# A change to a kernel

A Trainium2 kernel in Tile. Each change is traced through the code before it is run; then its result is given, and at the end why.

## The inputs

From the reference program:

~~~python
D_MODEL = 2048
BATCH = 1
SEQ = 256
DEPTH = 2
DEC_BATCH = 1
DEC_SEQ = 32
PAST_LEN = 256
CHUNK = 64
Q_BLOCK = 128
N_MIXERS = 2
N_RG = (DEPTH + 1) // 2
N_ATTN = DEPTH // 2
D_RNN = D_MODEL
RG_BLOCKS = 16
RG_BLK = D_RNN // RG_BLOCKS
RG_CONV_W = 4
RG_C = 8.0
N_HEADS = 8
HEAD_DIM = D_MODEL // (2 * N_HEADS)
D_ATT = 2 * N_HEADS * HEAD_DIM
D_FF = 5632
FFN_CONV_W = 3
EPS = 1e-6
NEG_INF = -1e30
kernel_name = "hybrid_rglru_diffattn_convffn_stream_step"
_drawn_inputs = setup_inputs
def setup_inputs(seed: int = 0) -> dict:
    key = jax.random.key(seed)
    ks = jax.random.split(key, 32)
    f32 = jnp.float32
    nrm = lambda k, shape, s: jax.random.normal(k, shape, f32) * s
    u_lam = jax.random.uniform(ks[13], (N_RG, D_RNN), f32, minval=0.9, maxval=0.999)
    return {
        "x_prompt": nrm(ks[0], (BATCH, SEQ, D_MODEL), 1.0),
        "x_sample": nrm(ks[1], (DEC_BATCH, DEC_SEQ, D_MODEL), 1.0),
        "state_rglru_conv": nrm(ks[2], (N_RG, DEC_BATCH, RG_CONV_W - 1, D_RNN), 1.0),
        "state_rglru_h": nrm(ks[3], (N_RG, DEC_BATCH, D_RNN), 0.5),
        "cache_attn_k": nrm(ks[4], (N_ATTN, DEC_BATCH, PAST_LEN, 2 * N_HEADS, HEAD_DIM), 1.0),
        "cache_attn_v": nrm(ks[5], (N_ATTN, DEC_BATCH, PAST_LEN, N_HEADS, 2 * HEAD_DIM), 1.0),
        "state_ffn_conv": nrm(ks[6], (DEPTH, DEC_BATCH, FFN_CONV_W - 1, 2 * D_FF), 1.0),
        "rg_norm": 1.0 + nrm(ks[7], (N_RG, D_MODEL), 0.02),
        "rg_w_in": nrm(ks[8], (N_RG, D_MODEL, 2 * D_RNN), D_MODEL ** -0.5),
        "rg_conv_w": nrm(ks[9], (N_RG, RG_CONV_W, D_RNN), RG_CONV_W ** -0.5),
        "rg_conv_b": nrm(ks[10], (N_RG, D_RNN), 0.01),
        "rg_gate_w": nrm(ks[11], (N_RG, RG_BLOCKS, RG_BLK, 2 * RG_BLK), RG_BLK ** -0.5),
        "rg_gate_b": nrm(ks[12], (N_RG, RG_BLOCKS, 2 * RG_BLK), 0.01),
        "rg_log_lambda": jnp.log(u_lam) - jnp.log1p(-u_lam),
        "rg_w_out": nrm(ks[14], (N_RG, D_RNN, D_MODEL), D_RNN ** -0.5),
        "at_norm": 1.0 + nrm(ks[15], (N_ATTN, D_MODEL), 0.02),
        "at_w_qkv": nrm(ks[16], (N_ATTN, D_MODEL, 3 * D_ATT), D_MODEL ** -0.5),
        "at_lambda": nrm(ks[17], (N_ATTN, 4, HEAD_DIM), 0.1),
        "at_subln": 1.0 + nrm(ks[18], (N_ATTN, 2 * HEAD_DIM), 0.02),
        "at_w_out": nrm(ks[19], (N_ATTN, D_ATT, D_MODEL), D_ATT ** -0.5),
        "ffn_norm": 1.0 + nrm(ks[20], (DEPTH, D_MODEL), 0.02),
        "ffn_w_up": nrm(ks[21], (DEPTH, D_MODEL, 2 * D_FF), D_MODEL ** -0.5),
        "ffn_conv_w": nrm(ks[22], (DEPTH, FFN_CONV_W, 2 * D_FF), FFN_CONV_W ** -0.5),
        "ffn_conv_b": nrm(ks[23], (DEPTH, 2 * D_FF), 0.01),
        "ffn_w_down": nrm(ks[24], (DEPTH, D_FF, D_MODEL), D_FF ** -0.5),
        "final_norm": 1.0 + nrm(ks[25], (D_MODEL,), 0.02),
    }
def setup_inputs(seed=0):
    import zlib
    import numpy as np
    out = dict(_drawn_inputs(seed))
    spreads = {}
    factors = {'rg_gate_b': 8.0,
     'at_norm': 2.732,
     'at_subln': 5.736,
     'ffn_conv_b': 4.666,
     'final_norm': 2.722}
    for name, (base, spread) in spreads.items():
        noise = np.random.default_rng([zlib.crc32(name.encode()), seed]).standard_normal(out[name].shape)
        drawn = base * np.exp(spread * noise) if base else spread * noise
        out[name] = __import__('jax').numpy.asarray(drawn.astype(out[name].dtype))
    for name, factor in factors.items():
        out[name] = (out[name] * factor).astype(out[name].dtype)
    return out
~~~

## The kernel

This version passes the check below.

~~~python
import math
from contextlib import ExitStack
import numpy as np
import concourse.bacc as bacc
import concourse.bass as bass
import concourse.tile as tile
from concourse import bass_utils, mybir
from concourse.masks import make_identity
F32 = mybir.dt.float32
F32R = mybir.dt.float32r
I32 = mybir.dt.int32
AF = mybir.ActivationFunctionType
OP = mybir.AluOpType
AX = mybir.AxisListType
P = 128
D = 2048
NS, NP = 32, 256
T = NS + NP
KC = D // P
DFF = 5632
NF = DFF // P
HALF = NF // 2
NH = 8
EPS = 1e-6
NEG = -1e30
LAM0 = 0.8 - 0.6 * math.exp(-0.3 * 1)
SCALE = 128.0 ** -0.5
REC_W = 296
REC_N = 292
REC_P = 36
UP_W = 292
UP_N = 290
UP_P = 34
RG_COLS = {}
FF_COLS = {}
def _cols(table, parts):
    off = 0
    for name, n in parts:
        table[name] = (off, n)
        off += n
    return off
N_RG = _cols(RG_COLS, [("norm", KC), ("cw", 4 * KC), ("cb", KC), ("gb", 2 * KC), ("ll", KC),
                       ("h0", KC), ("hist", 3 * KC), ("an", KC), ("sub", 2), ("fin", KC)])
N_FF = _cols(FF_COLS, [("n0", KC), ("n1", KC)]
             + [(f"{k}{l}", n * 2 * NF) for l in range(2) for k, n in (("w", 3), ("b", 1), ("h", 2))])
class Stream:
    def __init__(self):
        self.units = []
        self.pending = []
        self.done = set()
        self.seq = 0
    def at(self, due, fn):
        self.pending.append((due, self.seq, fn))
        self.seq += 1
    def chain(self, base, *stages):
        if stages:
            lag, fn = stages[0]
            def run():
                fn()
                self.chain(base, *stages[1:])
            self.at(base + lag, run)
    def run_due(self, now):
        while True:
            ready = [e for e in self.pending if e[0] <= now]
            if not ready:
                return
            e = min(ready, key=lambda a: (a[0], a[1]))
            self.pending.remove(e)
            e[2]()
    def force(self, keys):
        while any(k not in self.done for k in keys):
            e = min(self.pending, key=lambda a: (a[0], a[1]))
            self.pending.remove(e)
            e[2]()
def trunk(ctx, tc, d, prefetch=5, ahead=3):
    nc = tc.nc
    S = Stream()
    const = ctx.enter_context(tc.tile_pool(name="const", bufs=1))
    main = ctx.enter_context(tc.tile_pool(name="main", bufs=1))
    wpool = ctx.enter_context(tc.tile_pool(name="wpool", bufs=4))
    com = ctx.enter_context(tc.tile_pool(name="com", bufs=2))
    pacc = ctx.enter_context(tc.tile_pool(name="pacc", bufs=4, space=bass.MemoryType.PSUM))
    psS = ctx.enter_context(tc.tile_pool(name="psS", bufs=1, space=bass.MemoryType.PSUM))
    psA = ctx.enter_context(tc.tile_pool(name="psA", bufs=2, space=bass.MemoryType.PSUM))
    x = [main.tile([P, T], F32, tag=f"x{c}", name=f"x{c}") for c in range(KC)]
    xh = [main.tile([P, T], F32R, tag=f"xh{c}", name=f"xh{c}") for c in range(KC)]
    xl = [main.tile([P, T], F32R, tag=f"xl{c}", name=f"xl{c}") for c in range(KC)]
    Hh = [main.tile([P, T], F32R, tag=f"Hh{c}", name=f"Hh{c}") for c in range(KC)]
    Hl = [main.tile([P, T], F32R, tag=f"Hl{c}", name=f"Hl{c}") for c in range(KC)]
    crg = const.tile([P, N_RG], F32, tag="crg", name="crg")
    cff = const.tile([P, N_FF], F32, tag="cff", name="cff")
    ones = const.tile([P, P], F32, tag="ones", name="ones")
    ident = const.tile([P, P], F32, tag="ident", name="ident")
    lam = const.tile([P, 4], F32, tag="lam", name="lam")
    spc = const.tile([P, 6, KC], F32, tag="spc", name="spc")
    subc = const.tile([P, 2], F32, tag="subc", name="subc")
    st_conv = const.tile([P, KC, 2, 3], F32, tag="st_conv", name="st_conv")
    st_h = const.tile([P, KC, 2], F32, tag="st_h", name="st_h")
    st_ff = const.tile([P, 2 * NF, 2, 2], F32, tag="st_ff", name="st_ff")
    def rg(name, i, n=1):
        o = RG_COLS[name][0] + i
        return crg[:, o:o + n]
    def ff(name, i, n=1):
        o = FF_COLS[name][0] + i
        return cff[:, o:o + n]
    def r32(t):
        return t.bitcast(F32)
    def split(hi, lo, src):
        nc.scalar.activation(hi, src, AF.Copy)
        nc.vector.tensor_sub(lo, src, r32(hi))
    def norm_hi(c, gcol):
        nc.scalar.activation(xh[c], x[c], AF.Copy, scale=gcol)
    def norm_lo(c, gcol, key):
        nc.vector.scalar_tensor_tensor(xl[c], x[c], gcol, r32(xh[c]), op0=OP.mult, op1=OP.subtract)
        S.done.add((key, c))
    acc_box = {}
    def norm_sq(c):
        sq = com.tile([P, T], F32, tag="sq", name="sq", bufs=3)
        nc.scalar.activation(sq, x[c], AF.Square)
        if c == 0:
            acc_box["a"] = com.tile([P, T], F32, tag="ssq", name="ssq", bufs=1)
            nc.gpsimd.tensor_copy(acc_box["a"], sq)
        elif c == KC - 1:
            acc_box["b"] = sq
        else:
            nc.gpsimd.tensor_add(acc_box["a"], acc_box["a"], sq)
    def rsqrt_steps(total, n, tag, bufs):
        v = com.tile([P, T], F32, tag="nv", name="nv", bufs=1)
        z = com.tile([P, T], F32, tag="nz", name="nz", bufs=1)
        y = com.tile([P, T], F32, tag=tag, name=tag, bufs=bufs)
        def guess():
            nc.vector.tensor_scalar(v, total, 1.0 / n, EPS, op0=OP.mult, op1=OP.add)
            nc.vector.tensor_scalar(y.bitcast(I32), v.bitcast(I32), -0.5, float(0x5F3759DF),
                                    op0=OP.mult, op1=OP.add)
        def cubic():
            nc.vector.tensor_mul(z, y, y)
            nc.vector.tensor_mul(z, z, v)
            nc.vector.scalar_tensor_tensor(z, z, -10.0 / 3.0, z, op0=OP.add, op1=OP.mult)
            nc.vector.scalar_tensor_tensor(y, z, 5.0, y, op0=OP.add, op1=OP.mult)
        def newton():
            nc.vector.tensor_mul(z, y, y)
            nc.vector.scalar_tensor_tensor(z, z, -0.5 * (3.0 / 8.0) ** 3, v, op0=OP.mult, op1=OP.mult)
            nc.vector.scalar_tensor_tensor(y, z, 1.5 * 3.0 / 8.0, y, op0=OP.add, op1=OP.mult)
        return y, guess, cubic, newton
    def rsqrt_row(total, n, tag, bufs):
        y, *steps = rsqrt_steps(total, n, tag, bufs)
        for f in steps:
            f()
        return y
    rb_box = {}
    def norm_row(key):
        ps = psA.tile([P, 512], F32, tag="A", name="ssq_ps")
        nc.tensor.matmul(ps[:, :T], ones, acc_box["a"], start=True, stop=False)
        nc.tensor.matmul(ps[:, :T], ones, acc_box["b"], start=False, stop=True)
        rb_box["r"] = rsqrt_row(ps[:, :T], D, "rb", 1)
        S.done.add((key, "r"))
    def evac_scaled(dst, ps, key):
        S.force([(key, "r")])
        nc.vector.tensor_mul(dst, ps, rb_box["r"][:, :ps.shape[-1]])
    def tile_units(src, m, k0, cuts, hi, lo, need, done, bank=None):
        st = {"ps": None, "bank": bank}
        out = []
        n = sum(cuts)
        a = 0
        for w in cuts:
            ks = list(range(a, a + w))
            out.append(dict(src=src[m, :, (k0 + a) * P:(k0 + a + w) * P], ks=ks, hi=hi, lo=lo, st=st,
                            first=a == 0, last=a + w == n, need=[need(k) for k in ks], done=done,
                            pre=None))
            a += w
        return out
    def phase(tiles, group):
        out = []
        head, rest = tiles[:group], tiles[group:]
        for i in range(max(len(t) for t in head)):
            for t in head:
                if i < len(t):
                    out.append(t[i])
        for t in rest:
            out += t
        S.units += out
        return out
    def residual_done(m, gcol, key, final):
        def done(i, ps):
            def s1():
                nc.vector.tensor_add(x[m], x[m], ps[:, :T])
                if final is None:
                    return
                if final:
                    norm_sq(m)
                    nc.scalar.activation(x[m], x[m], AF.Copy, scale=gcol)
                    S.done.add((key, m))
                    return
                norm_hi(m, gcol)
                norm_sq(m)
                S.at(i + 2, lambda: norm_lo(m, gcol, key))
            S.at(i + 1, s1)
            if final is not None and m == KC - 1:
                S.at(i + 3, lambda: norm_row(key))
        return done
    rgp_cm = tc.tile_pool(name="rgp", bufs=2)
    rgp = rgp_cm.__enter__()
    pools = {"rg": (rgp_cm, rgp)}
    recbuf = [rgp.tile([P, REC_W], F32, tag=f"rec{i}", name=f"rec{i}", bufs=1) for i in range(2)]
    lamb = rgp.tile([P, 4, P], F32, tag="lamb", name="lamb", bufs=1)
    rgs = {}
    gws = {}
    def gate_weights_load(n):
        raw = rgp.tile([P, 256], F32, tag="gwr", name="gwr")
        nc.sync.dma_start(raw, d["w_gate"][n])
        gws[n] = raw
    def gate_weights_split(n):
        hi = rgp.tile([P, 256], F32R, tag="gwh", name="gwh")
        lo = rgp.tile([P, 256], F32R, tag="gwl", name="gwl")
        split(hi, lo, gws[n])
        gws[n] = (hi, lo)
    def rec_done(n):
        def done(i, ps):
            buf = recbuf[n % 2]
            e = rgs[n] = {}
            k = n % 2
            def s1():
                gate_weights_load(n)
                nc.gpsimd.tensor_copy(buf[:, 0:3], rg("hist", 3 * n, 3))
                S.force([("n0", "r")])
                rb = rb_box["r"]
                nc.vector.tensor_mul(buf[:, 3:35], ps[:, 0:NS], rb[:, 0:NS])
                nc.vector.tensor_mul(buf[:, 39:295], ps[:, NS:T], rb[:, NS:T])
                e["xc"] = rgp.tile([P, REC_N], F32, tag="xc", name="xc", bufs=4)
                nc.scalar.activation(e["xc"], buf[:, 0:REC_N], AF.Identity,
                                     scale=rg("cw", n), bias=rg("cb", n))
                nc.gpsimd.tensor_copy(st_conv[:, n, 0, :], buf[:, 292:295])
                nc.gpsimd.tensor_copy(st_conv[:, n, 1, :], buf[:, 32:35])
            def s2():
                for t in range(1, 4):
                    nc.vector.scalar_tensor_tensor(e["xc"], buf[:, t:t + REC_N], rg("cw", t * KC + n),
                                                   e["xc"], op0=OP.mult, op1=OP.add)
            def s3():
                e["h"] = rgp.tile([P, REC_N], F32R, tag="xch", name="xch")
                nc.scalar.activation(e["h"], e["xc"], AF.Copy)
                gate_weights_split(n)
            def s4():
                e["l"] = rgp.tile([P, REC_N], F32R, tag="xcl", name="xcl")
                nc.vector.tensor_sub(e["l"], e["xc"], r32(e["h"]))
            def s6():
                gp = psS.tile([P, 2, 512], F32, tag="S", name="gate_ps")
                e["gp"] = gp
                wh, wl = gws[n]
                for j in range(2):
                    c0 = j * P
                    o = gp[:, j, :REC_N]
                    nc.tensor.matmul(o, wh[:, c0:c0 + P], e["h"], start=True, stop=False)
                    nc.tensor.matmul(o, wh[:, c0:c0 + P], e["l"], start=False, stop=False)
                    nc.tensor.matmul(o, wl[:, c0:c0 + P], e["h"], start=False, stop=True)
            def s7():
                gp = e["gp"]
                r = rgp.tile([P, REC_N], F32, tag="r", name="r", bufs=2)
                e["i"] = rgp.tile([P, REC_N], F32, tag="ip", name="ip", bufs=4)
                nc.scalar.activation(r, gp[:, 0, :REC_N], AF.Sigmoid, bias=rg("gb", 2 * n))
                nc.scalar.activation(e["i"], gp[:, 1, :REC_N], AF.Sigmoid, bias=rg("gb", 2 * n + 1))
                e["t"] = rgp.tile([P, REC_N], F32, tag="t", name="t", bufs=4)
                nc.scalar.activation(e["t"], r, AF.Tanh, scale=spc[:, 0, n:n + 1])
                e["q"] = rgp.tile([P, REC_N], F32, tag="q", name="q", bufs=2)
                nc.scalar.activation(e["q"], e["t"], AF.Copy, bias=1.0)
                nc.gpsimd.tensor_mul(e["i"], e["i"], e["xc"])
            def s8():
                nc.vector.reciprocal(e["q"], e["q"])
                nc.gpsimd.tensor_mul(e["i"], e["i"], e["q"])
            def s9():
                e["a"] = rgp.tile([P, REC_N], F32, tag="a", name="a", bufs=4)
                nc.scalar.activation(e["a"], e["q"], AF.Copy, scale=2.0, bias=-1.0)
            stages = [(1, s1), (2, s2), (3, s3), (4, s4), (6, s6), (7, s7), (8, s8), (9, s9)]
            if k == 1:
                def s10():
                    for q in (n - 1, n):
                        u = rgs[q]
                        nc.scalar.activation(u["t"], u["t"], AF.Sqrt, scale=4.0)
                        nc.gpsimd.tensor_mul(u["i"], u["i"], u["t"])
                def s11(q):
                    def f():
                        u = rgs[q]
                        u["hs"] = rgp.tile([P, T], F32, tag="hs", name="hs", bufs=4)
                        nc.vector.tensor_tensor_scan(u["hs"][:, 0:NS], u["a"][:, 0:NS], u["i"][:, 0:NS],
                                                     rg("h0", q), op0=OP.mult, op1=OP.add)
                        nc.vector.tensor_tensor_scan(u["hs"][:, NS:T], u["a"][:, REC_P:REC_N],
                                                     u["i"][:, REC_P:REC_N], 0.0,
                                                     op0=OP.mult, op1=OP.add)
                        nc.gpsimd.tensor_copy(st_h[:, q, :], u["hs"][:, NS - 1:T:NP])
                        S.done.add(("hs", q))
                    return f
                stages += [(10, s10), (11, s11(n - 1)), (12, s11(n))]
            S.chain(i, *stages)
        return done
    def gate_done(n):
        def done(i, ps):
            e = {}
            k = n % 2
            def s1():
                e["y"] = rgp.tile([P, T], F32, tag="y", name="y", bufs=4)
                evac_scaled(e["y"], ps[:, :T], "n0")
            def s2():
                nc.scalar.activation(e["y"], e["y"], AF.Gelu_apprx_tanh)
            def s3():
                S.force([("hs", n)])
                nc.gpsimd.tensor_mul(e["y"], e["y"], rgs[n]["hs"])
            def s4():
                nc.scalar.activation(Hh[n], e["y"], AF.Copy)
            def s5():
                nc.vector.tensor_sub(Hl[n], e["y"], r32(Hh[n]))
                S.done.add(("H0", n))
            w = 0 if k else 2
            S.chain(i, (1, s1), (2 + w, s2), (3 + w, s3), (4 + w, s4), (5 + w, s5))
        return done
    ffx = {}
    def up_done(l, half, j, branch, pair):
        def done(i, ps):
            f = branch * NF + half * HALF + j
            key = f"n{2 * l + 1}"
            def s1():
                buf = pair.setdefault(("buf", branch), ffx["buf"][ffx["n"] % 3])
                ffx["n"] += 1
                nc.gpsimd.tensor_copy(buf[:, 0:2], ff(f"h{l}", 2 * f, 2))
                S.force([(key, "r")])
                rb = rb_box["r"]
                nc.vector.tensor_mul(buf[:, 2:34], ps[:, 0:NS], rb[:, 0:NS])
                nc.vector.tensor_mul(buf[:, 36:292], ps[:, NS:T], rb[:, NS:T])
                c = pair[branch] = ffx["pool"].tile([P, UP_N], F32, tag=f"c{branch}", name="c")
                nc.scalar.activation(c, buf[:, 0:UP_N], AF.Identity,
                                     scale=ff(f"w{l}", f), bias=ff(f"b{l}", f))
                nc.gpsimd.tensor_copy(st_ff[:, f, 0, :], buf[:, 290:292])
                nc.gpsimd.tensor_copy(st_ff[:, f, 1, :], buf[:, 32:34])
            def s2():
                c, buf = pair[branch], pair[("buf", branch)]
                for t in range(1, 3):
                    nc.vector.scalar_tensor_tensor(c, buf[:, t:t + UP_N], ff(f"w{l}", t * 2 * NF + f), c,
                                                   op0=OP.mult, op1=OP.add)
            def s3():
                nc.scalar.activation(pair[0], pair[0], AF.Gelu_apprx_tanh)
            def s3b():
                h = pair["h"] = ffx["pool"].tile([P, T], F32, tag="h", name="h")
                g, u = pair[0], pair[1]
                nc.vector.tensor_mul(h[:, 0:NS], g[:, 0:NS], u[:, 0:NS])
                nc.vector.tensor_mul(h[:, NS:T], g[:, UP_P:UP_N], u[:, UP_P:UP_N])
                nc.scalar.activation(ffx["h"][j], h, AF.Copy)
            def s4():
                nc.vector.tensor_sub(ffx["l"][j], pair["h"], r32(ffx["h"][j]))
                S.done.add((("up", l, half), j))
            if branch == 0:
                S.chain(i, (1, s1), (2, s2), (3, s3))
            else:
                S.chain(i, (1, s1), (2, s2), (3, s3b), (4, s4))
        return done
    at = {}
    def head_cache_load(h):
        p = at["pool"]
        kr = p.tile([P, 2, NP], F32, tag="kr", name="kr", bufs=1)
        vr = p.tile([P, 2, NP], F32, tag="vr", name="vr", bufs=1)
        nc.sync.dma_start(kr, d["cache_k"][h])
        nc.sync.dma_start(vr, d["cache_v"][h])
        at[("cr", h)] = (kr, vr)
    def head_cache_split(h, nm):
        p = at["pool"]
        w = T if nm == "k" else NP
        hi = p.tile([P, 2, w], F32R, tag=f"c{nm}h", name="ch", bufs=1)
        lo = p.tile([P, 2, w], F32R, tag=f"c{nm}l", name="cl", bufs=1)
        split(hi[:, :, 0:NP], lo[:, :, 0:NP], at[("cr", h)][nm == "v"])
        at[("c" + nm, h)] = (hi, lo)
    def qk_done(h, which, j):
        def done(i, ps):
            e = {}
            def s1():
                if which == "q" and j == 0:
                    head_cache_load(h)
                p = at["pool"]
                e["f"] = p.tile([P, T], F32, tag="qkf", name="qkf", bufs=3)
                evac_scaled(e["f"], ps[:, :T], "n2")
                e["h"] = p.tile([P, T], F32R, tag=f"{which}h{j}", name="qkh", bufs=1)
                nc.scalar.activation(e["h"], e["f"], AF.Copy)
            def s2():
                p = at["pool"]
                e["l"] = p.tile([P, T], F32R, tag=f"{which}l{j}", name="qkl", bufs=1)
                nc.vector.tensor_sub(e["l"], e["f"], r32(e["h"]))
                at[(which, h, j)] = (e["h"], e["l"])
                if which == "k":
                    ckh, ckl = at[("ck", h)]
                    nc.scalar.activation(ckh[:, j, NP:T], e["f"][:, 0:NS], AF.Copy)
                    nc.vector.tensor_sub(ckl[:, j, NP:T], e["f"][:, 0:NS], r32(ckh)[:, j, NP:T])
                if which == "q" and j == 1:
                    head_cache_split(h, "k")
            S.chain(i, (1, s1), (2, s2))
            if which == "k":
                S.at(i + 3, lambda: nc.sync.dma_start(d["o_k"][2 * h + j], e["f"]))
                if j == 1:
                    lags = (5, 6, 8, 11, 12) if h < NH - 1 else (4, 5, 6, 8, 9)
                    S.chain(i, *[(t, lambda f=f: f(h)) for t, f in
                                 zip(lags, (scores, softmax, combine, probs_t, probs_lo))])
                    S.at(i + 3, lambda: head_cache_split(h, "v"))
        return done
    def mm3(o, a, b, start=True, stop=True):
        (ah, al), (bh, bl) = a, b
        nc.tensor.matmul(o, ah, bh, start=start, stop=False)
        nc.tensor.matmul(o, ah, bl, start=False, stop=False)
        nc.tensor.matmul(o, al, bh, start=False, stop=stop)
    def cut(pair, *sl):
        return tuple(t[sl] for t in pair)
    def scores(h):
        al = slice(None)
        sp = psS.tile([P, 2, 512], F32, tag="S", name="sc_ps")
        at[("sp", h)] = sp
        at[("ss", h)] = []
        for j in range(2):
            q, k = at[("q", h, j)], at[("k", h, j)]
            mm3(sp[:, j, 0:128], cut(q, al, slice(32, 160)), cut(k, al, slice(32, 160)))
            mm3(sp[:, j, 128:384], cut(q, al, slice(160, 288)), cut(k, al, slice(32, 288)))
            ss = psA.tile([P, 512], F32, tag="A", name="ss_ps")
            ck = cut(at[("ck", h)], al, j)
            mm3(ss[:, 0:T], cut(q, al, slice(0, 128)), ck)
            at[("ss", h)].append(ss)
        nc.vector.memset(sp[0:64, :, 64:128], NEG)
        nc.vector.memset(sp[0:64, :, 320:384], NEG)
    def softmax(h):
        p = at["pool"]
        sp, ss = at[("sp", h)], at[("ss", h)]
        mx = p.tile([P, 6], F32, tag="mx", name="mx")
        sm = p.tile([P, 6], F32, tag="sm", name="sm")
        mxs = p.tile([P, 2], F32, tag="mxs", name="mxs")
        sms = p.tile([P, 2], F32, tag="sms", name="sms")
        nc.vector.tensor_reduce(mx[:, 0:2], sp[:, :, 0:128], axis=AX.X, op=OP.max)
        nc.vector.tensor_reduce(mx[:, 2:4], sp[:, :, 128:384], axis=AX.X, op=OP.max)
        nc.vector.tensor_scalar(mx[:, 0:4], mx[:, 0:4], -SCALE, None, op0=OP.mult)
        for j in range(2):
            nc.vector.tensor_reduce(mxs[0:NS, j:j + 1], ss[j][0:NS, 0:T], axis=AX.X, op=OP.max)
        nc.vector.tensor_scalar(mxs[0:NS], mxs[0:NS], -SCALE, None, op0=OP.mult)
        pp = p.tile([P, 2, 384], F32, tag="pp", name="pp", bufs=1)
        pps = p.tile([P, 2, T], F32, tag="pps", name="pps", bufs=1)
        for b, (lo, hi) in enumerate(((0, 128), (128, 384))):
            for j in range(2):
                c = 2 * b + j
                nc.scalar.activation(pp[:, j, lo:hi], sp[:, j, lo:hi], AF.Exp, scale=SCALE,
                                     bias=mx[:, c:c + 1], accum_out=sm[:, c:c + 1])
        for j in range(2):
            nc.scalar.activation(pps[0:NS, j, :], ss[j][0:NS, 0:T], AF.Exp, scale=SCALE,
                                 bias=mxs[0:NS, j:j + 1], accum_out=sms[0:NS, j:j + 1])
        at[("p", h)] = (pp, pps, sm, sms)
    def combine(h):
        pp, pps, sm, sms = at[("p", h)]
        nc.vector.reciprocal(sm[:, 0:4], sm[:, 0:4])
        nc.vector.reciprocal(sms[0:NS], sms[0:NS])
        for c in (1, 3):
            nc.vector.tensor_scalar(sm[:, c:c + 1], sm[:, c:c + 1], lam[:, 3:4], None, op0=OP.mult)
        nc.vector.tensor_scalar(sms[0:NS, 1:2], sms[0:NS, 1:2], lam[0:NS, 3:4], None, op0=OP.mult)
        for b, (lo, hi) in enumerate(((0, 128), (128, 384))):
            nc.vector.tensor_scalar(pp[:, 0, lo:hi], pp[:, 0, lo:hi], sm[:, 2 * b:2 * b + 1], None,
                                    op0=OP.mult)
            nc.vector.scalar_tensor_tensor(pp[:, 0, lo:hi], pp[:, 1, lo:hi], sm[:, 2 * b + 1:2 * b + 2],
                                           pp[:, 0, lo:hi], op0=OP.mult, op1=OP.add)
        nc.vector.tensor_scalar(pps[0:NS, 0, :], pps[0:NS, 0, :], sms[0:NS, 0:1], None, op0=OP.mult)
        nc.vector.scalar_tensor_tensor(pps[0:NS, 0, :], pps[0:NS, 1, :], sms[0:NS, 1:2],
                                       pps[0:NS, 0, :], op0=OP.mult, op1=OP.add)
    def probs_t(h):
        p = at["pool"]
        pp, pps = at[("p", h)][:2]
        tp = psA.tile([P, 512], F32, tag="A", name="pt_ps")
        for b in range(2):
            nc.tensor.transpose(tp[:, 32 * b:32 * b + 32], pps[0:NS, 0, 128 * b:128 * b + 128],
                                ident[0:NS, 0:NS])
        for b in range(3):
            nc.tensor.transpose(tp[:, 64 + 128 * b:192 + 128 * b], pp[:, 0, 128 * b:128 * b + 128], ident)
        nc.tensor.transpose(tp[0:NS, 448:480], pps[0:NS, 0, 256:288], ident[0:NS, 0:NS])
        hi = p.tile([P, 480], F32R, tag="pth", name="pth", bufs=1)
        lo = p.tile([P, 480], F32R, tag="ptl", name="ptl", bufs=1)
        nc.scalar.activation(hi[:, 0:448], tp[:, 0:448], AF.Copy)
        nc.scalar.activation(hi[0:NS, 448:480], tp[0:NS, 448:480], AF.Copy)
        at[("pt", h)] = (hi, lo, tp)
    def probs_lo(h):
        hi, lo, tp = at[("pt", h)]
        nc.vector.tensor_sub(lo[:, 0:448], tp[:, 0:448], r32(hi)[:, 0:448])
        nc.vector.tensor_sub(lo[0:NS, 448:480], tp[0:NS, 448:480], r32(hi)[0:NS, 448:480])
        S.done.add(("pt", h))
    def v_done(h, e_):
        def done(i, ps):
            def s1():
                f = at["pool"].tile([P, T], F32, tag="vf", name="vf")
                evac_scaled(f, ps[:, :T], "n2")
                at[("vf", h, e_)] = f
            def s2():
                p = at["pool"]
                tp = psS.tile([P, 2, 512], F32, tag="S", name="vt_ps")
                for z in range(2):
                    f = at[("vf", h, z)]
                    nc.tensor.transpose(tp[:, 0, 128 * z:128 * z + 128], f[:, 32:160], ident)
                    nc.tensor.transpose(tp[:, 0, 256 + 128 * z:384 + 128 * z], f[:, 160:288], ident)
                    nc.tensor.transpose(tp[0:NS, 1, 128 * z:128 * z + 128], f[:, 0:32], ident)
                vh, vl = (p.tile([P, 512], F32R, tag="vp" + z, name="vp", bufs=1) for z in "hl")
                sh, sl = (p.tile([P, 256], F32R, tag="vs" + z, name="vs", bufs=1) for z in "hl")
                nc.scalar.activation(vh, tp[:, 0, :], AF.Copy)
                nc.scalar.activation(sh[0:NS], tp[0:NS, 1, 0:256], AF.Copy)
                nc.vector.tensor_sub(vl, tp[:, 0, :], r32(vh))
                nc.vector.tensor_sub(sl[0:NS], tp[0:NS, 1, 0:256], r32(sh)[0:NS])
                at[("v", h)] = (vh, vl)
                at[("vs", h)] = (sh, sl)
            S.at(i + 1, s1)
            S.at(i + 3, lambda: nc.sync.dma_start(d["o_v"][2 * h + e_], at[("vf", h, e_)]))
            if e_ == 1:
                lags = (4, 9, 11) if h < NH - 1 else (2, 6, 7)
                S.chain(i, (lags[0], s2), (lags[1], lambda: av(h)), (lags[2], lambda: subln(h, i + lags[2])))
        return done
    def av(h):
        S.force([("pt", h)])
        p = at["pool"]
        pt = at[("pt", h)][:2]
        cv = at[("cv", h)]
        al = slice(None)
        at[("o", h)] = []
        sqs = []
        for e_ in range(2):
            c = slice(128 * e_, 128 * e_ + 128)
            o = psA.tile([P, 512], F32, tag="A", name="o_ps")
            v0 = cut(at[("v", h)], al, slice(128 * e_, 128 * e_ + 128))
            v1 = cut(at[("v", h)], al, slice(256 + 128 * e_, 384 + 128 * e_))
            vs = cut(at[("vs", h)], slice(0, NS), c)
            mm3(o[:, 0:32], cut(cv, al, 0, c), cut(pt, al, slice(0, 32)), stop=False)
            mm3(o[:, 0:32], cut(cv, al, 1, c), cut(pt, al, slice(32, 64)), start=False, stop=False)
            mm3(o[:, 0:32], vs, cut(pt, slice(0, NS), slice(448, 480)), start=False)
            mm3(o[:, 32:288], v0, cut(pt, al, slice(64, 320)), stop=False)
            mm3(o[:, 160:288], v1, cut(pt, al, slice(320, 448)), start=False)
            sq = p.tile([P, T], F32, tag="osq", name="osq")
            nc.scalar.activation(sq, o[:, :T], AF.Square)
            os_ = p.tile([P, T], F32, tag="os", name="os")
            nc.scalar.activation(os_, o[:, :T], AF.Copy, scale=subc[:, e_:e_ + 1])
            at[("o", h)].append(os_)
            sqs.append(sq)
        nc.gpsimd.tensor_add(sqs[0], sqs[0], sqs[1])
        at[("osq", h)] = sqs[0]
    def subln(h, now):
        ps = psA.tile([P, 512], F32, tag="A", name="osq_ps")
        nc.tensor.matmul(ps[:, :T], ones, at[("osq", h)], start=True, stop=True)
        r, *steps = rsqrt_steps(ps[:, :T], 256, "ro", 1)
        def out():
            for e_ in range(2):
                nc.vector.tensor_mul(at[("o", h)][e_], at[("o", h)][e_], r)
                nc.scalar.activation(Hh[2 * h + e_], at[("o", h)][e_], AF.Copy)
        def out_lo():
            for e_ in range(2):
                c = 2 * h + e_
                nc.vector.tensor_sub(Hl[c], at[("o", h)][e_], r32(Hh[c]))
                S.done.add(("H1", c))
        steps += [out, out_lo]
        steps[0]()
        lags = (1, 2, 4, 5) if h < NH - 1 else (0, 0, 0, 0)
        S.chain(now, *zip(lags, steps[1:]))
    def need_of(key):
        return lambda k: (key, k)
    order = [("r", 0), ("r", 1), ("g", 0), ("g", 1), ("r", 2), ("r", 3)]
    for n in range(4, KC, 2):
        order += [("r", n), ("r", n + 1), ("g", n - 2), ("g", n - 1)]
    order += [("g", KC - 2), ("g", KC - 1)]
    tiles = [tile_units(d["w_in"], n + (KC if w == "r" else 0), 0, [8, 8] if (w, n) != ("r", 0) else [2, 2, 4, 8], xh, xl, need_of("n0"),
                        rec_done(n) if w == "r" else gate_done(n)) for w, n in order]
    S.units += tiles[0][:2]
    tiles[0] = tiles[0][2:]
    phase(tiles, 4)
    def open_pool(name, old):
        def f():
            if old:
                cm = pools.pop(old)[0]
                cm.__exit__(None, None, None)
            cm = tc.tile_pool(name=name, bufs=2)
            pools[name] = (cm, cm.__enter__())
        return f
    phase([tile_units(d["w_rg_out"], m, 0, [8, 8], Hh, Hl, need_of("H0"),
                           residual_done(m, ff("n0", m), "n1", False)) for m in range(KC)], 4)
    def ffn(l, nkey_next, gnext, final, old):
        name = f"ffn{l}"
        def begin():
            open_pool(name, old)()
            p = pools[name][1]
            ffx["pool"] = p
            ffx["n"] = 0
            ffx["h"] = Hh + [p.tile([P, T], F32R, tag=f"Hh{c}", name="Hhx", bufs=1) for c in range(KC, HALF)]
            ffx["l"] = Hl + [p.tile([P, T], F32R, tag=f"Hl{c}", name="Hlx", bufs=1) for c in range(KC, HALF)]
            ffx["buf"] = [p.tile([P, UP_W], F32, tag=f"up{c}", name=f"up{c}", bufs=1) for c in range(3)]
            for b in ffx["buf"]:
                nc.gpsimd.memset(b[:, 34:36], 0.0)
        for half in range(2):
            tiles = []
            for j in range(HALF):
                pair = {}
                for br in range(2):
                    m = br * NF + half * HALF + j
                    tiles.append(tile_units(d[f"w_up{l}"], m, 0, [8, 8], xh, xl, need_of(f"n{2 * l + 1}"),
                                            up_done(l, half, j, br, pair)))
            us = phase(tiles, 4 if half == 0 else 1)
            if half == 0:
                us[0]["pre"] = begin
            hi, lo = LazyList(ffx, "h"), LazyList(ffx, "l")
            phase([tile_units(d[f"w_dn{l}"], m, half * HALF, [8, 7, 7], hi, lo, need_of(("up", l, half)),
                              residual_done(m, gnext(m), nkey_next, None if half == 0 else final))
                   for m in range(KC)], 4)
    class LazyList:
        def __init__(self, box, key):
            self.box, self.key = box, key
        def __getitem__(self, i):
            return self.box[self.key][i]
    ffn(0, "n2", lambda m: rg("an", m), False, "rg")
    def attn_begin():
        nc.scalar.dma_start(d["o_ffn0"], st_ff.rearrange("p f s r -> p (f s r)"))
        open_pool("attn", "ffn0")()
        at["pool"] = pools["attn"][1]
    tiles = []
    for h in range(NH):
        for w, base in (("q", 0), ("k", KC)):
            for j in range(2):
                tiles.append(tile_units(d["w_qkv"], base + 2 * h + j, 0, [8, 8], xh, xl, need_of("n2"),
                                        qk_done(h, w, j)))
        for e_ in range(2):
            tiles.append(tile_units(d["w_qkv"], 2 * KC + 2 * h + e_, 0, [8, 8], xh, xl, need_of("n2"),
                                    v_done(h, e_)))
    ua = phase(tiles, 4)
    ua[0]["pre"] = attn_begin
    phase([tile_units(d["w_at_out"], m, 0, [8, 6, 2] if m < 6 else [8, 8], Hh, Hl, need_of("H1"),
                      residual_done(m, ff("n1", m), "n3", False), m - 4 if m in (4, 5) else None)
           for m in range(KC)], 6)
    ffn(1, "n4", lambda m: rg("fin", m), True, "attn")
    S.at(len(S.units) - 3 * KC + 8,
         lambda: nc.sync.dma_start(d["o_ffn1"], st_ff.rearrange("p f s r -> p (f s r)")))
    units = S.units
    def load(u):
        u["raw"] = wpool.tile([P, 1024], F32, tag="wr", name="wr", bufs=4)
        n = len(u["ks"]) * P
        nc.sync.dma_start(u["raw"][:, :n], u["src"])
    def cut_hi(u):
        n = len(u["ks"]) * P
        u["wh"] = wpool.tile([P, 1024], F32R, tag="wh", name="wh")
        nc.scalar.activation(u["wh"][:, :n], u["raw"][:, :n], AF.Copy)
    def cut_lo(u):
        n = len(u["ks"]) * P
        u["wl"] = wpool.tile([P, 1024], F32R, tag="wl", name="wl")
        nc.vector.tensor_sub(u["wl"][:, :n], u["raw"][:, :n], r32(u["wh"])[:, :n])
    def cutw(u):
        cut_hi(u)
        cut_lo(u)
    nc.vector.memset(ones, 1.0)
    for b in recbuf:
        nc.gpsimd.memset(b, 0.0)
    def load_x(a, b):
        for c in range(a, b):
            nc.sync.dma_start(x[c], d["x"][c])
    def split_x(a, b):
        for c in range(a, b):
            norm_hi(c, rg("norm", c))
            norm_lo(c, rg("norm", c), "n0")
    def square_x(a, b):
        for c in range(a, b):
            norm_sq(c)
    nc.sync.dma_start(crg, d["p_rg"])
    for i, (a, b) in enumerate(((0, 2), (2, 4), (4, 8))):
        load(units[i])
        load_x(a, b)
    load(units[3])
    load_x(8, 12)
    load(units[4])
    load_x(12, KC)
    make_identity(nc, ident)
    for i, (a, b) in enumerate(((0, 2), (2, 4), (4, 8))):
        cutw(units[i])
        split_x(a, b)
    cutw(units[3])
    def side_loads():
        nc.sync.dma_start(cff, d["p_ff"])
        nc.sync.dma_start(lamb, d["p_lam"].partition_broadcast(P))
    def coef():
        l = rg("ll", 0, KC)
        o, e, s, s2, q, _ = (spc[:, i, :] for i in range(6))
        nc.scalar.activation(e, l, AF.Abs)
        nc.scalar.activation(e, e, AF.Exp, scale=-1.0)
        nc.vector.tensor_scalar(s, e, 2.0, None, op0=OP.add)
        nc.vector.reciprocal(s, s)
        nc.vector.tensor_mul(s, s, e)
        nc.vector.tensor_mul(s2, s, s)
        nc.vector.memset(q, 1.0 / 17)
        for k in range(7, -1, -1):
            nc.vector.tensor_mul(q, q, s2)
            nc.vector.tensor_scalar(q, q, 1.0 / (2 * k + 1), None, op0=OP.add)
        nc.vector.tensor_mul(q, q, s)
        nc.vector.tensor_scalar(o, l, -1.0, 0.0, op0=OP.mult, op1=OP.max)
        nc.vector.scalar_tensor_tensor(o, q, 2.0, o, op0=OP.mult, op1=OP.add)
        nc.vector.tensor_scalar(o, o, 4.0, None, op0=OP.mult)
    def lam_setup():
        pr = lamb[:, 0:4:2, :]
        nc.vector.tensor_mul(pr, lamb[:, 0:4:2, :], lamb[:, 1:4:2, :])
        nc.vector.tensor_reduce(lam[:, 0:2], pr, axis=AX.X, op=OP.add)
        nc.scalar.activation(lam[:, 0:2], lam[:, 0:2], AF.Exp)
        nc.vector.tensor_sub(lam[:, 2:3], lam[:, 1:2], lam[:, 0:1])
        nc.vector.tensor_scalar(lam[:, 3:4], lam[:, 2:3], -LAM0, None, op0=OP.add)
        nc.vector.tensor_scalar(subc, rg("sub", 0, 2), 1.0 - LAM0, None, op0=OP.mult)
    S.at(1, lambda: split_x(8, 12))
    S.at(2, lambda: split_x(12, KC))
    S.at(2, lambda: square_x(0, 8))
    S.at(3, lambda: square_x(8, KC))
    S.at(7, lambda: norm_row("n0"))
    S.at(9, coef)
    S.at(12, side_loads)
    S.at(40, lam_setup)
    rg_end = 64 + 14
    def rg_states():
        nc.scalar.dma_start(d["o_conv"], st_conv.rearrange("p c s r -> p (c s r)"))
        nc.scalar.dma_start(d["o_h"], st_h.rearrange("p c s -> p (c s)"))
    S.at(rg_end, rg_states)
    spare = {}
    dma_ptr, cut_ptr = 5, 4
    for i, u in enumerate(units):
        while dma_ptr < len(units) and dma_ptr <= i + prefetch:
            load(units[dma_ptr])
            dma_ptr += 1
        cuts = units[cut_ptr:i + ahead + 1]
        cut_ptr += len(cuts)
        for c in cuts:
            cut_hi(c)
        S.run_due(i)
        for c in cuts:
            cut_lo(c)
        if u["pre"]:
            u["pre"]()
        S.force(u["need"])
        if u["first"]:
            bank = u["st"]["bank"]
            if bank is None:
                u["st"]["ps"] = pacc.tile([P, 512], F32, tag="acc", name="acc")
            else:
                if bank == 0:
                    spare["ps"] = psS.tile([P, 2, 512], F32, tag="S", name="spare")
                u["st"]["ps"] = spare["ps"][:, bank, :]
        ps = u["st"]["ps"]
        nk = len(u["ks"])
        for z, k in enumerate(u["ks"]):
            o = ps[:, :T]
            wh, wl = u["wh"][:, z * P:(z + 1) * P], u["wl"][:, z * P:(z + 1) * P]
            h, lo = u["hi"][k], u["lo"][k]
            nc.tensor.matmul(o, wh, h, start=u["first"] and z == 0, stop=False)
            nc.tensor.matmul(o, wh, lo, start=False, stop=False)
            nc.tensor.matmul(o, wl, h, start=False, stop=u["last"] and z == nk - 1)
        if u["last"]:
            u["done"](i, ps)
    S.run_due(10 ** 9)
    rb = rb_box["r"]
    for c in range(KC):
        eng = nc.gpsimd if c % 3 == 2 else nc.vector
        eng.tensor_mul(x[c], x[c], rb)
        nc.sync.dma_start(d["y"][c], x[c])
    for cm, _ in list(pools.values())[::-1]:
        cm.__exit__(None, None, None)
def build(arrays, outs):
    nc = bacc.Bacc("TRN2", target_bir_lowering=False, num_devices=1)
    d = {}
    for k, a in arrays.items():
        d[k] = nc.dram_tensor(k, a.shape, mybir.dt.from_np(a.dtype), kind="ExternalInput").ap()
    for k, s in outs.items():
        d[k] = nc.dram_tensor(k, s, F32, kind="ExternalOutput").ap()
    with tile.TileContext(nc) as tc, ExitStack() as ctx:
        with tc.manual_schedule():
            trunk(ctx, tc, d)
    nc.finalize()
    return nc
def vec(a):
    a = a.reshape(-1, a.shape[-1] // P, P)
    return a.transpose(2, 0, 1).reshape(P, -1)
def rows(a):
    a = a.reshape(a.shape[0], -1, P)
    return a.transpose(2, 1, 0).reshape(P, -1)
def weight(a):
    k, m = a.shape
    return np.ascontiguousarray(
        a.reshape(k // P, P, m // P, P).transpose(2, 1, 0, 3)).reshape(m // P, P, k)
def kernel(x_prompt, x_sample, state_rglru_conv, state_rglru_h, cache_attn_k, cache_attn_v,
           state_ffn_conv, rg_norm, rg_w_in, rg_conv_w, rg_conv_b, rg_gate_w, rg_gate_b,
           rg_log_lambda, rg_w_out, at_norm, at_w_qkv, at_lambda, at_subln, at_w_out,
           ffn_norm, ffn_w_up, ffn_conv_w, ffn_conv_b, ffn_w_down, final_norm):
    g = {k: np.asarray(v) for k, v in locals().items()}
    a = {}
    xt = np.concatenate([g["x_sample"][0], g["x_prompt"][0]], axis=0)
    a["x"] = np.ascontiguousarray(xt.T).reshape(KC, P, T)
    a["p_rg"] = np.ascontiguousarray(np.concatenate([
        vec(g["rg_norm"]), vec(g["rg_conv_w"][0]), vec(g["rg_conv_b"]),
        rows(g["rg_gate_b"][0].reshape(KC, 2, P).transpose(1, 0, 2).reshape(2, D)),
        vec(g["rg_log_lambda"]), vec(g["state_rglru_h"][0]), rows(g["state_rglru_conv"][0, 0]),
        vec(g["at_norm"]), vec(g["at_subln"]), vec(g["final_norm"][None])], axis=1))
    parts = [vec(g["ffn_norm"][0:1]), vec(g["ffn_norm"][1:2])]
    for l in range(2):
        parts += [vec(g["ffn_conv_w"][l]), vec(g["ffn_conv_b"][l:l + 1]), rows(g["state_ffn_conv"][l, 0])]
    a["p_ff"] = np.ascontiguousarray(np.concatenate(parts, axis=1))
    a["p_lam"] = np.ascontiguousarray(g["at_lambda"][0])
    a["w_gate"] = np.ascontiguousarray(g["rg_gate_w"][0])
    a["w_in"] = weight(g["rg_w_in"][0])
    a["w_rg_out"] = weight(g["rg_w_out"][0])
    a["w_qkv"] = weight(g["at_w_qkv"][0])
    a["w_at_out"] = weight(g["at_w_out"][0])
    for l in range(2):
        a[f"w_up{l}"] = weight(g["ffn_w_up"][l])
        a[f"w_dn{l}"] = weight(g["ffn_w_down"][l])
    a["cache_k"] = np.ascontiguousarray(
        g["cache_attn_k"][0, 0].reshape(NP, NH, 2, P).transpose(1, 3, 2, 0))
    a["cache_v"] = np.ascontiguousarray(
        g["cache_attn_v"][0, 0].reshape(2, P, NH, 256).transpose(2, 1, 0, 3))
    outs = {"y": (KC, P, T), "o_conv": (P, KC * 6), "o_h": (P, KC * 2), "o_k": (2 * NH, P, T),
            "o_v": (2 * NH, P, T), "o_ffn0": (P, 8 * NF), "o_ffn1": (P, 8 * NF)}
    nc = build(a, outs)
    res = bass_utils.run_bass_kernel_spmd(nc, [a], core_ids=[0]).results[0]
    r = {k: np.asarray(res[k]) for k in outs}
    y = r["y"].reshape(D, T).T
    conv = r["o_conv"].reshape(P, KC, 2, 3).transpose(2, 3, 1, 0).reshape(2, 1, 1, 3, D)
    hst = r["o_h"].reshape(P, KC, 2).transpose(2, 1, 0).reshape(2, 1, 1, D)
    k = r["o_k"].reshape(D, T).T
    v = r["o_v"].reshape(D, T).T
    fc = np.stack([r[f"o_ffn{l}"].reshape(P, 2 * NF, 2, 2).transpose(2, 3, 1, 0).reshape(2, 2, 2 * DFF)
                   for l in range(2)])
    c = np.ascontiguousarray
    return (c(y[NS:][None]), c(y[:NS][None]),
            c(conv[0]), c(hst[1]), c(k[NS:].reshape(1, 1, NP, 2 * NH, P)),
            c(v[NS:].reshape(1, 1, NP, NH, 256)), c(fc[:, 0][:, None]),
            c(conv[1]), c(hst[0]), c(k[:NS].reshape(1, 1, NS, 2 * NH, P)),
            c(v[:NS].reshape(1, 1, NS, NH, 256)), c(fc[:, 1][:, None]))
~~~

## The check

Each version is built for the chip and then run in the instruction-level simulator with its race detector on. The run must end, and the outputs must be finite and agree with the reference within bounds. A version can fail by a data race, a semaphore race, a deadlock, NaN or inf, wrong values, a read of memory that it has not written, or a refusal by the build. The simulator fills memory that was never written with NaN and refuses most reads of bytes that still belong to an earlier tile. Tile gives a tile its slot at its first write; tiles of one tag take their slots in the order in which the code first writes them, while other ready work may be reordered; a deadlock over slots is found when the kernel is built. The race detector takes semaphore waits and drains, with what follows from them, as order. Queue order serves between TensorE's matmuls and transposes, except in the row-tile case below; on another engine it does not order a compute instruction's write after an earlier compute instruction's read, whatever the distance. It also counts as data races, when nothing orders them, two engines on one PSUM bank and 32-partition quadrant, reads included; two matmuls from different row tiles of one tiling mode into one bank and quadrant; and two Pool instructions in which different Q7 cores both read or both write the same 16 partitions, the cores being counted from each operand's start partition. A wait on an engine's compute instruction covers its earlier compute instructions. Most reads of SBUF or PSUM bytes last written under another tensor's name are refused, padding included.

## Change 1, to the kernel above

~~~diff
--- before.py
+++ after.py
@@ -114,12 +114,18 @@
         nc.vector.scalar_tensor_tensor(xl[c], x[c], gcol, r32(xh[c]), op0=OP.mult, op1=OP.subtract)
         S.done.add((key, c))
     acc_box = {}
-    def norm_sq(c):
+    def norm_sq(c, odd=False):
         sq = com.tile([P, T], F32, tag="sq", name="sq", bufs=3)
         nc.scalar.activation(sq, x[c], AF.Square)
         if c == 0:
             acc_box["a"] = com.tile([P, T], F32, tag="ssq", name="ssq", bufs=1)
             nc.gpsimd.tensor_copy(acc_box["a"], sq)
+        elif odd:
+            if c == 1:
+                acc_box["b"] = rgp.tile([P, T], F32, tag="t", name="ssq1", bufs=4)
+                nc.vector.tensor_copy(acc_box["b"], sq)
+            else:
+                nc.vector.tensor_add(acc_box["b"], acc_box["b"], sq)
         elif c == KC - 1:
             acc_box["b"] = sq
         else:
@@ -269,7 +275,9 @@
             def s9():
                 e["a"] = rgp.tile([P, REC_N], F32, tag="a", name="a", bufs=4)
                 nc.scalar.activation(e["a"], e["q"], AF.Copy, scale=2.0, bias=-1.0)
-            stages = [(1, s1), (2, s2), (3, s3), (4, s4), (6, s6), (7, s7), (8, s8), (9, s9)]
+            w = 3 if n < 2 else 0
+            stages = [(1, s1), (2, s2), (3, s3), (4, s4)]
+            stages += [(t + w, f) for t, f in ((6, s6), (7, s7), (8, s8), (9, s9))]
             if k == 1:
                 def s10():
                     for q in (n - 1, n):
@@ -288,7 +296,7 @@
                         nc.gpsimd.tensor_copy(st_h[:, q, :], u["hs"][:, NS - 1:T:NP])
                         S.done.add(("hs", q))
                     return f
-                stages += [(10, s10), (11, s11(n - 1)), (12, s11(n))]
+                stages += [(10 + w, s10), (11 + w, s11(n - 1)), (12 + w, s11(n))]
             S.chain(i, *stages)
         return done
     def gate_done(n):
@@ -301,7 +309,6 @@
             def s2():
                 nc.scalar.activation(e["y"], e["y"], AF.Gelu_apprx_tanh)
             def s3():
-                S.force([("hs", n)])
                 nc.gpsimd.tensor_mul(e["y"], e["y"], rgs[n]["hs"])
             def s4():
                 nc.scalar.activation(Hh[n], e["y"], AF.Copy)
@@ -309,7 +316,17 @@
                 nc.vector.tensor_sub(Hl[n], e["y"], r32(Hh[n]))
                 S.done.add(("H0", n))
             w = 0 if k else 2
-            S.chain(i, (1, s1), (2 + w, s2), (3 + w, s3), (4 + w, s4), (5 + w, s5))
+            S.at(i + 1, s1)
+            S.at(i + 2 + w, s2)
+            due = [i + 3 + w]
+            def poll():
+                if ("hs", n) in S.done:
+                    s3()
+                    S.chain(due[0], (1, s4), (2, s5))
+                else:
+                    due[0] += 1
+                    S.at(due[0], poll)
+            S.at(due[0], poll)
         return done
     ffx = {}
     def up_done(l, half, j, branch, pair):
@@ -618,7 +635,7 @@
                                     v_done(h, e_)))
     ua = phase(tiles, 4)
     ua[0]["pre"] = attn_begin
-    phase([tile_units(d["w_at_out"], m, 0, [8, 6, 2] if m < 6 else [8, 8], Hh, Hl, need_of("H1"),
+    phase([tile_units(d["w_at_out"], m, 0, [8, 4, 4] if m < 6 else [8, 8], Hh, Hl, need_of("H1"),
                       residual_done(m, ff("n1", m), "n3", False), m - 4 if m in (4, 5) else None)
            for m in range(KC)], 6)
     ffn(1, "n4", lambda m: rg("fin", m), True, "attn")
@@ -652,15 +669,14 @@
             norm_lo(c, rg("norm", c), "n0")
     def square_x(a, b):
         for c in range(a, b):
-            norm_sq(c)
+            norm_sq(c, odd=c % 2 == 1)
     nc.sync.dma_start(crg, d["p_rg"])
     for i, (a, b) in enumerate(((0, 2), (2, 4), (4, 8))):
         load(units[i])
         load_x(a, b)
     load(units[3])
-    load_x(8, 12)
     load(units[4])
-    load_x(12, KC)
+    load_x(8, KC)
     make_identity(nc, ident)
     for i, (a, b) in enumerate(((0, 2), (2, 4), (4, 8))):
         cutw(units[i])
@@ -674,18 +690,18 @@
         o, e, s, s2, q, _ = (spc[:, i, :] for i in range(6))
         nc.scalar.activation(e, l, AF.Abs)
         nc.scalar.activation(e, e, AF.Exp, scale=-1.0)
-        nc.vector.tensor_scalar(s, e, 2.0, None, op0=OP.add)
+        nc.gpsimd.tensor_scalar(s, e, 2.0, None, op0=OP.add)
         nc.vector.reciprocal(s, s)
-        nc.vector.tensor_mul(s, s, e)
-        nc.vector.tensor_mul(s2, s, s)
-        nc.vector.memset(q, 1.0 / 17)
+        nc.gpsimd.tensor_mul(s, s, e)
+        nc.gpsimd.tensor_mul(s2, s, s)
+        nc.gpsimd.memset(q, 1.0 / 17)
         for k in range(7, -1, -1):
-            nc.vector.tensor_mul(q, q, s2)
-            nc.vector.tensor_scalar(q, q, 1.0 / (2 * k + 1), None, op0=OP.add)
-        nc.vector.tensor_mul(q, q, s)
-        nc.vector.tensor_scalar(o, l, -1.0, 0.0, op0=OP.mult, op1=OP.max)
-        nc.vector.scalar_tensor_tensor(o, q, 2.0, o, op0=OP.mult, op1=OP.add)
-        nc.vector.tensor_scalar(o, o, 4.0, None, op0=OP.mult)
+            nc.gpsimd.tensor_mul(q, q, s2)
+            nc.gpsimd.tensor_scalar(q, q, 1.0 / (2 * k + 1), None, op0=OP.add)
+        nc.gpsimd.tensor_mul(q, q, s)
+        nc.gpsimd.tensor_scalar(q, q, 8.0, None, op0=OP.mult)
+        nc.gpsimd.tensor_scalar(o, l, -4.0, 0.0, op0=OP.mult, op1=OP.max)
+        nc.gpsimd.tensor_add(o, o, q)
     def lam_setup():
         pr = lamb[:, 0:4:2, :]
         nc.vector.tensor_mul(pr, lamb[:, 0:4:2, :], lamb[:, 1:4:2, :])
@@ -696,8 +712,8 @@
         nc.vector.tensor_scalar(subc, rg("sub", 0, 2), 1.0 - LAM0, None, op0=OP.mult)
     S.at(1, lambda: split_x(8, 12))
     S.at(2, lambda: split_x(12, KC))
-    S.at(2, lambda: square_x(0, 8))
-    S.at(3, lambda: square_x(8, KC))
+    for i in range(4):
+        S.at(3 + i, lambda a=4 * i: square_x(a, a + 4))
     S.at(7, lambda: norm_row("n0"))
     S.at(9, coef)
     S.at(12, side_loads)
~~~

### Trace

1. The hunks, in order.
- `norm_sq(c, odd)`: odd chunks add on VectorE into a new tile `ssq1` in `rgp`, tag `t`, 4 slots.
- `rec_done`: for n < 2 the stages s6 to s11 move 3 units later. This touches tags `S`, `xch`, `xcl`, `gwh`, `gwl`, `xc`, `r`, `ip`, `t`, `q`, `a`, `hs`.
- `gate_done`: the force on `("hs", n)` becomes a poll that re-registers itself. It touches `y` and `hs`.
- `w_at_out`: the cuts [8,6,2] become [8,4,4].
- `square_x` passes `odd`; `load(units[4])` moves ahead of all of `load_x(8, KC)`.
- `coef`: VectorE operations on `spc` move to Pool, with the factor 4 folded in.
- The squares are spread over dues 3, 4, 5 and 6.

2. `norm_sq`. Chunk 0 copies into `ssq`, even chunks add on Pool, c = 1 copies into `ssq1`, and 3..15 odd add on VectorE. Chunk 15 enters `elif odd` before `c == KC - 1`, so `b` stays `ssq1`. `norm_row` sums a and b through `ones`: all 16 squares, once each. Later norms call `norm_sq(m)` with odd False and keep the old path. `rgp` is bound before the first call. Is b complete before `norm_row`? The squares are due at 3..6 and the row at 7, and the data dependency orders the matmul.

3. Tag `t`: `ssq1` is first, then t0, t1, t2; t3 is fifth and needs one slot. `ssq1` was last read by the `norm_row` matmul of due 7, far earlier. The 288 columns fit the 292-column slot. Closed.

4. Loads. `load(units[4])` is the fifth `wr` tile on 4 slots, emitted before `cutw(units[0])`. Could the sync queue stall for ever? `cutw(units[0])` needs only raw 0, already queued ahead, and its ScalarE and VectorE halves precede anything that needs x8..x15. The queue is released.

5. `coef` on Pool: [128,16] fp32 SBUF operands, immediate scalars, no PSUM. Each core reads its own partitions, so no core reads another's output. The value is 8q + max(-4l, 0), equal to 4(2q + max(-l, 0)). `spc[:, 0]` is emitted at due 9 and first read in s7 at 16. The reciprocal on VectorE between Pool operations is a tracked dependency.

6. Cuts [8,4,4] keep 16 chunks and three units per tile, so every unit index stays. First and last flags follow `a == 0` and `a + w == n`. Nothing breaks there.

7. Poll. If `("hs", n)` is absent, due rises by one, so `run_due(now)` ends; under `force`, which pops the least due, the hs chains still advance. s4 and s5 follow s3 by 1 and 2. `y` has 4 slots: y0 and y1 wait until hs at 21 and 22, y2 starts at 20 and y3 at 22, y4 at 28. Enough slots.

8. Unit numbers for the recurrence. r0 takes 0, 1, 2, 6; r1 takes 3, 7; g0 takes 4, 8; g1 takes 5, 9; r2 takes 10, 11; r3 takes 12, 13; r4 takes 14, 15. The bases are rec0 6, rec1 7, rec2 11, rec3 13.
- rec0: s3 9, s4 10, s6 15, s7 16, s8 17, s9 18.
- rec1: s3 10, s4 11, s6 16, s7 17, s8 18, s9 19.
- rec2 (w = 0): s3 14, s4 15, s6 17, s7 18.
- rec3: s3 16, s6 19, s7 20.
No force advances these: `n0` keys are done, and the gate force that used to pull rec0 and rec1 forward is gone.

9. Tags `xch` and `gwh`, 2 slots. s3(2) at 14 writes the third tile while s6(0), the last reader of the first, is emitted at 15. Does ScalarE block TensorE? Before s6(0), TensorE needs only unit 14, whose weights were cut at i = 11 and whose accumulator slot was evacuated at 9. s6(0) needs operands from dues 9 and 10. TensorE gets there by itself and frees the slots: a stall only.

10. Tag `S`, one slot. At 16, s6(1) is emitted before s7(0); at 17, s6(2) before s7(1). The writer is TensorE and the readers are on ScalarE, which has nothing ahead of them that needs the blocked matmuls. These resolve as well.

11. Tag `q`, `bufs=2`. q0 is written in s7(0) at 16, q1 in s7(1) at 17, q2 in s7(2) at 18. The last reader of q0 is s9(0) at 18: `nc.scalar.activation(e["a"], e["q"], AF.Copy, scale=2.0, bias=-1.0)`. The last reader of q1 is s9(1) at 19. Which comes first within due 18? Ties go by `seq`, the order of registration.
- s6(2), due 17, was registered when s4(2) ran at 15.
- s7(1) and s8(0), both due 17, were registered during 16.
- So at 17 the order is s6(2), s7(1), s8(0), and they register s7(2), s8(1), s9(0) for 18 in that order.
At 18, s7(2) therefore precedes s9(0).

12. What s7(2) does: `nc.scalar.activation(e["q"], e["t"], AF.Copy, bias=1.0)` is q2's first write, on ScalarE. Both `q` slots are occupied, and neither can be released before s9(0), which is also on ScalarE and stands behind this write. The trace is under `tc.manual_schedule()`, so the written order per engine is taken to be kept; ScalarE's queue is strict FIFO, as the Trainium skill's PSUM page states. Unlike steps 9 and 10, waiter and releaser share an engine: the write waits for a release that needs a later instruction of its own queue. How far a manual schedule may reorder is not printed; only such reordering would rescue it.

13. Did the earlier schedule have this pair? There s7(2) was at 18 and s9(0) at 15 at the latest, so q0 was free. In steady state s7(4) is at 22 after s9(2) at 20, and s7(5) at 24 after s9(3) at 22. The inversion belongs to the 3-unit shift alone.

14. Other shifted tags. xc4 at 16 is emitted after s7(0), which was registered at 15, while s1(4) was registered at the end of unit 15. xc5 at 18 follows s7(1) at 17. `r2` follows the reads of r0 at 16. `ip`, `t` and `a` have 4 slots: t4, the sixth tile of its tag, comes at 22 after s10 at 20.

15. Weighing: sums, coefficients, cuts and polls hold. The one fault is the third `q` tile, whose writer stands ahead of the reader that frees its slot on the same in-order engine. It is met when the build assigns slots, before any simulation. The forecast is a deadlock over the slots of `q`, with possible ScalarE reordering as the only doubt.

Verdict before the run: it deadlocks (chance of passing: 14 in 100).

### Result

The version deadlocked.

~~~text
DeadlockException: Deadlock detected!
Tile wr_1090 (needed by I-1091, InstDMACopy from kernel.py::648) is waiting for a slot of tag 'wr' (without tag= or offset=, a tile's tag is its name) of pool 'wpool' (bufs=4); all of that tag's slots are held by wr_1044, wr_870, wr_932, wr_985.
Tile q_995 (needed by I-996, InstActivation from kernel.py::270) is waiting for a slot of tag 'q' (without tag= or offset=, a tile's tag is its name) of pool 'rgp' (bufs=2); all of that tag's slots are held by q_887, q_949.
If the tiles on a line above must be live at the same time, raise bufs= for their tag or give some of them another tag.
  line 823, in kernel: nc = build(a, outs)
  line 776, in build: with tile.TileContext(nc) as tc, ExitStack() as ctx:
~~~

## Trying a fix

Steps 11 and 12 found this fault. `q_995`, written by ScalarE's I-996, is q2; `q_887` and `q_949` are q0 and q1, filling `bufs=2`. The `wr_1090` line likely follows from it: the stalled ScalarE holds up the weight cuts. A third `q` slot removes the wait.

~~~diff
--- before.py
+++ after.py
@@ -267,5 +267,5 @@
                 e["t"] = rgp.tile([P, REC_N], F32, tag="t", name="t", bufs=4)
                 nc.scalar.activation(e["t"], r, AF.Tanh, scale=spc[:, 0, n:n + 1])
-                e["q"] = rgp.tile([P, REC_N], F32, tag="q", name="q", bufs=2)
+                e["q"] = rgp.tile([P, REC_N], F32, tag="q", name="q", bufs=3)
                 nc.scalar.activation(e["q"], e["t"], AF.Copy, bias=1.0)
                 nc.gpsimd.tensor_mul(e["i"], e["i"], e["xc"])
~~~

With three slots q2 needs no release at 18; q3 at 20 follows `s9(0)` at 18, q4 at 22 follows `s9(1)` at 19, and q5 at 24 follows `s9(2)` at 20. The slot adds 1168 bytes per partition to about 207000, under the roughly 212992 usable. Other tags of the shifted stages keep their releases ahead, except in the stalls of steps 9 and 10, where the last reader sits on another engine that is not blocked. The remaining risk is padding or a later fault that this deadlock hid. Chance of passing: 86 in 100.

The patched version passed the check.

The run confirms that a third `q` slot ends the deadlock and that the change passes with it; the patched version was not run on a chip. The patch cures the fault: q2 no longer waits on `s9(0)`. It adds no order, keeps every part of the change, and takes 1168 more bytes per partition before padding. The forecast's total of about 207000 bytes was not measured. No hunk was tested alone.

## Why change 1 failed

The deciding rule is strict FIFO on ScalarE, from the Trainium skill's PSUM page, with the written order kept: a first write must not stand ahead of the read on its own queue that frees its slot. Before the change, the unshifted stages put `s9(0)` ahead of `s7(2)`, so two `q` slots were enough.

On a chip. The build stops while the instructions are being ordered, so no program exists and nothing reaches a chip.

The trace in hindsight. The forecast before the first run was right. Step 11 decided it with the tie at due 18, and step 12 closed the cycle on ScalarE's queue. Step 12 rested on an assumption, that `tc.manual_schedule()` keeps the written order; the message is consistent with it, and no reordering rescued this build. The stalls that steps 4, 9 and 10 called harmless stopped nothing in the patched version, which keeps the whole change.

To carry over. When some iterations of a staged pipeline are delayed and later ones are not, list for each tag with few slots the due time and tie order of the next tile's first write and the old tile's last read. If both sit on one in-order engine and the written order is kept, as under `tc.manual_schedule()`, the likely cures are to write the read first, to give the tag another slot, or to give some of the tiles another tag. The same holds where the read sits on another engine but depends on an instruction that stands behind the waiting write.
